# A change to a kernel

A Trainium2 kernel in Tile for eight cores. Each change is traced through the code before it is run; then its result is given, and at the end why.

## The inputs

From the reference program:

~~~python
D_MODEL = 1024
BATCH = 1
SEQ = 512
DEPTH = 2
GRID_W = 64
CTX_LEN = 256
A_HEADS = 4
A_HD = 64
A_WIDTH = A_HEADS * 2 * A_HD
B_HEADS = 8
B_HD = 64
B_WIDTH = B_HEADS * B_HD
B_DECAY_RANK = 64
B_ICL_RANK = 64
B_GATE_RANK = 128
C_WIDTH = 512
N_BRANCH = 3
IN_SIZES = (A_WIDTH, A_WIDTH, A_WIDTH,
            B_WIDTH, B_WIDTH, B_WIDTH,
            B_DECAY_RANK, B_ICL_RANK, B_GATE_RANK,
            C_WIDTH, C_WIDTH, C_WIDTH,
            N_BRANCH * D_MODEL)
N_IN = 3 * A_WIDTH + 3 * B_WIDTH + B_DECAY_RANK + B_ICL_RANK + B_GATE_RANK + 3 * C_WIDTH + N_BRANCH * D_MODEL
N_EXPERTS = 16
EXPERT_FF = 1024
CAPACITY_FACTOR = 2
ROPE_THETA = 10000.0
Q_BLOCK = 128
NORM_EPS = 1e-6
GN_EPS = 64e-5
kernel_name = "hybrid_diffusion_trunk"
~~~

The reference program's inputs, by name, type and shape, before any split over the cores:

~~~text
x: bfloat16 [1, 512, 1024]
c: bfloat16 [1, 1024]
ctx: bfloat16 [1, 256, 1024]
c_ctx: bfloat16 [1024]
norm1_g: bfloat16 [2, 1024]
norm2_g: bfloat16 [2, 1024]
ada_w: bfloat16 [2, 1024, 6144]
ada_b: bfloat16 [2, 6144]
w_in: bfloat16 [2, 1024, 7936]
q_norm_g: bfloat16 [2, 64]
k_norm_g: bfloat16 [2, 64]
diff_lambda: bfloat16 [2, 4, 64]
diff_subln_g: bfloat16 [2, 128]
rwkv_conv_w: bfloat16 [2, 3, 1536]
rwkv_w0: bfloat16 [2, 2, 512]
rwkv_w_up: bfloat16 [2, 2, 64, 512]
rwkv_a0: bfloat16 [2, 2, 512]
rwkv_a_up: bfloat16 [2, 2, 64, 512]
rwkv_g_up: bfloat16 [2, 128, 512]
rwkv_k_k: bfloat16 [2, 512]
rwkv_k_a: bfloat16 [2, 512]
rwkv_r_k: bfloat16 [2, 8, 64]
rwkv_ln_g: bfloat16 [2, 512]
rwkv_ln_b: bfloat16 [2, 512]
conv_w: bfloat16 [2, 3, 512]
w_branch: bfloat16 [2, 3, 512, 1024]
w_out: bfloat16 [2, 1024, 1024]
router_w: bfloat16 [2, 1024, 16]
exp_w1: bfloat16 [2, 16, 1024, 1024]
exp_w3: bfloat16 [2, 16, 1024, 1024]
exp_w2: bfloat16 [2, 16, 1024, 1024]
~~~

## The kernel

This version passes the check below. Parts that the changes do not touch are left out, as marked.

~~~python
import contextlib
import math
import numpy as np
from concourse import bass, mybir
from concourse.kernels.custom_comms import mesh
ALL = ("core_a", "core_b", "hbm")
BF = mybir.dt.bfloat16
F16 = mybir.dt.float16
F32 = mybir.dt.float32
FR = mybir.dt.float32r
ACT = mybir.ActivationFunctionType
ALU = mybir.AluOpType
AX = mybir.AxisListType
G8 = [list(range(8))]
# ... lines 15 to 35 left out
    }
def _consts():
    c = {}
    p = np.arange(128)
    j = p[:, None]
    t = p[None, :]
    dd = j // 64
    jj = j % 64
# ... lines 44 to 50 stand in the diff
        w = 1 << i
        blk = (jj // (2 * w)) == (tt // (2 * w))
        jo, to = (jj // w) % 2, (tt // w) % 2
        lv[:, i] = blk & np.where(dd == 0, (jo == 0) & (to == 1), (jo == 1) & (to == 0))
    lv[:, 0] *= -1.0
    c["levels"] = lv.astype(np.float16)
    same = (j // 64) == (t // 64)
    si = np.where(same, (j <= t) - 0.5, 0.0)
    sx = np.where(same, (j < t) - 0.5, 0.0)
    c["tri"] = np.stack([np.concatenate([si, sx], 1), np.concatenate([sx, si], 1)], 1).astype(np.float32)
    c["ramp"] = np.stack([np.concatenate([si.sum(0), sx.sum(0)]), np.concatenate([sx.sum(0), si.sum(0)])]).astype(np.float16)
    c["rsel"] = np.stack([np.arange(128) < 64, np.arange(128) >= 64]).astype(np.float16)
    pr = np.zeros((128, 2, 2, 64), np.float32)
    for q in range(64):
        pr[q, 0, :, q] = 1
        pr[64 + q, 1, :, q] = 1
    c["prk"] = pr.reshape(128, 256)
    c["cen"] = np.concatenate([np.eye(64) - 1.0 / 64] * 2, 0).astype(np.float32)
    c["id16"] = np.eye(128, dtype=np.float16)
    c["id32"] = np.eye(128, dtype=np.float32)
    c["i2"] = np.concatenate([np.eye(64), np.eye(64)], 0).astype(np.float32)
    rows = 512 // 64
    half = 32
    inv = np.power(10000.0, -np.arange(0, half, 2, dtype=np.float32) / half).astype(np.float32)
    r = np.repeat(np.arange(rows, dtype=np.float32), 64)
    col = np.tile(np.arange(64, dtype=np.float32), rows)
    ang = np.concatenate([r[:, None] * inv, col[:, None] * inv], -1).astype(np.float32)
    cs = np.stack([np.cos(ang), np.sin(ang)], 1).astype(np.float32)
    own = np.zeros((8, 96, 2, 32), np.float32)
# ... lines 80 to 82 left out
    io = np.zeros((2, 2, 64), np.float32)
    for i, n in enumerate((512, 256)):
        sl = np.arange(64)
        io[i, 0] = n - 1 - sl
        io[i, 1] = n - 1 - 2 * sl
    c["iota"] = np.broadcast_to(io, (128, 2, 2, 64)).copy()
    fac = np.zeros((8, 96), np.float32)
    for k in range(8):
        fac[k, :64] = 1.0 - (64 * k + np.arange(64)) * 2.0 ** -23
        fac[k, 64:] = 1.0 - (32 * k + np.arange(32)) * 2.0 ** -23
    c["fac"] = fac
    sg = np.ones((128, 2), np.float32) * (-0.5 * math.exp(-0.5))
# ... lines 95 to 97 left out
    for nm, keys in (("pk32", ("iota", "sgn", "prk", "cen", "i2")), ("pk16", ("id16", "masks", "levels"))):
        c[nm] = np.concatenate([c[k].reshape(128, -1) for k in keys], 1)
        c[nm + "_at"] = {}
        o = 0
        for k in keys:
            n = c[k].reshape(128, -1).shape[1]
            c[nm + "_at"][k] = (o, n, c[k].shape)
# ... lines 105 to 107 left out
NLAT, NCTX = 512, 256
EXPH = math.exp(-0.5)
def kernel(tc, ins, outs):
    K(tc, ins, outs).run()
class K:
    def __init__(self, tc, ins, outs):
        self.tc, self.nc, self.ins, self.outs = tc, tc.nc, ins, outs
        self.n = 0
        self.pp = None
    def ps(self, shape=(128, 512), dt=F32):
        self.n += 1
        pool = self.pp or (self.ppr if self.n % 8 < 5 else self.ppa)
        return pool.tile(list(shape), dt, name=f"ps{self.n}", tag="ps")
    def mm(self, out, lhsT, rhs, start=True, stop=True):
        self.last_mm = self.nc.tensor.matmul(out, lhsT, rhs, start=start, stop=stop)
        return self.last_mm
    def tr(self, out, in_):
        k = in_.shape[0]
        idn = self.id16 if in_.dtype == F16 else (self.idb if in_.dtype == BF else self.id32)
        self.nc.tensor.transpose(out, in_, idn[0:k, 0:k])
    def tt(self, out, a, b, op, eng=None):
        return (eng or self.nc.vector).tensor_tensor(out, a, b, op)
    def ts(self, out, a, s1, s2=None, op0=ALU.mult, op1=None, eng=None):
        eng = eng or self.nc.vector
        if op1 is None:
            return eng.tensor_scalar(out, a, s1, None, op0)
        return eng.tensor_scalar(out, a, s1, s2, op0, op1)
    def stt(self, out, a, s, b, op0, op1):
        self.nc.vector.scalar_tensor_tensor(out, a, s, b, op0, op1)
    def act(self, out, in_, f=ACT.Copy, **kw):
        return self.nc.scalar.activation(out, in_, f, **kw)
    def run(self):
        nc, tc = self.nc, self.tc
        with (
            tc.sbuf_pool(name="cst", bufs=1) as self.cp,
            tc.sbuf_pool(name="wts", bufs=1) as self.wp,
            tc.sbuf_pool(name="xp", bufs=1) as self.xp,
            tc.psum_pool(name="pr", bufs=5) as self.ppr,
            tc.psum_pool(name="pa", bufs=3) as self.ppa,
        ):
            self.pid = nc.partition_id()
            self.right = contextlib.ExitStack()
            wq = self.right.enter_context(tc.sbuf_pool(name="wq0", bufs=1, side="right", reuse_waits="tile"))
            with tc.sbuf_pool(name="st", bufs=1, side="right", reuse_waits="tile") as self.sp:
                self.E = []
                self.setup()
                self.W1 = self.load_first(0, wq)
                self.ada(0, self.aw)
                self.setup_late()
            for l in range(2):
                self.layer(l)
    def const(self, name, q=None):
        a = CST[name]
        dt0 = F16 if a.dtype == np.float16 else F32
        dr = self.nc.inline_tensor(a, name="c_" + name)
        t = self.cp.tile(list(a.shape), dt0, name="k_" + name)
        (q or self.nc.sync).dma_start(out=t[:], in_=dr[:])
        return t
    def setup(self):
# ... lines 167 to 169 left out
        nc.sync.dma_start(out=crow[0:8, :], in_=self.ins["c"].rearrange("o (k p) -> (o k) p", p=128))
        nc.sync.dma_start(out=crow[8:16, :], in_=self.ins["c_ctx"].rearrange("(k p) -> k p", p=128))
        nc.sync.dma_start(out=rows[0:12, :], in_=self.ins["ada_b"].rearrange("l (k p) -> (l k) p", p=128))
        nc.sync.dma_start(out=rows[12:28, :], in_=self.ins["norm1_g"].rearrange("l (k p) -> (l k) p", p=128))
        nc.sync.dma_start(out=rows[28:44, :], in_=self.ins["norm2_g"].rearrange("l (k p) -> (l k) p", p=128))
        xt = self.sp.tile([96, 1024], BF, name="xt")
        nc.scalar.dma_start(out=xt[0:64, :], in_=self.ins["x"][0])
        nc.scalar.dma_start(out=xt[64:96, :], in_=self.ins["ctx"][0])
        self.id32 = self.const("id32", nc.scalar)
        aw = self.aw = self.sp.tile([128, 8, 768], BF, name="aw0")
        for h in range(2):
            (nc.sync if h else nc.scalar).dma_start(out=aw[:, 4 * h:4 * h + 4], in_=self.ins["ada_w"][0, 512 * h:512 * h + 512].rearrange("(k p) f -> p k f", p=128))
        self.idb = self.cp.tile([128, 128], BF, name="idb")
        self.idr = self.cp.tile([128, 128], FR, name="idr")
        nc.vector.tensor_copy(self.idr[:], self.id32[:])
        nc.vector.tensor_copy(self.idb[:], self.id32[:])
        self.zero = self.cp.tile([128, 64], F32, name="zero")
        nc.gpsimd.memset(self.zero[:], 0.0)
# ... lines 188 to 192 left out
        one = self.cp.tile([128, 128], F32, name="one")
# ... lines 194 to 215 left out
    def setup_late(self):
        nc = self.nc
        self.i2h = self.cp.tile([128, 64], F16, name="i2h")
# ... lines 219 to 223 left out
        for nm in ("pk16", "pk32"):
# ... lines 225 to 259 left out
        for nm, src in (("A1", sc1[:, 0]), ("S1", v[:, 0]), ("G1", v[:, 2]), ("A2", sc1[:, 1]), ("S2", v[:, 3]), ("G2", v[:, 5])):
# ... lines 261 to 265 left out
    def par(self, out, in_, l, nm, op, nt=96, eng=None):
# ... lines 267 to 272 left out
    def norm(self, pool, nt, l, A, S, nm, keep=False, xn=None, h=None):
# ... lines 274 to 291 left out
        ms = pool.tile([nt, 2], F32, name="ms" + nm)
        self.ts(ms[:], p[:], 1.0 / 1024, 1e-6, ALU.mult, ALU.add)
        rs = pool.tile([nt, 1], F32, name="rs" + nm)
# ... lines 295 to 314 left out
    def load_first(self, l, wq):
        nc, ins, wp, pid = self.nc, self.ins, self.wp, self.pid
        win = ins["w_in"][l]
        W = {}
# ... lines 319 to 331 left out
        W["qk"] = wq.tile([128, 8, 1024], BF, name=f"w_qk{l}", tag="ew")
# ... lines 333 to 338 left out
    def small_loads(self, l, W):
        nc, ins, wp, pid = self.nc, self.ins, self.wp, self.pid
# ... lines 341 to 343 left out
        two = lambda x: x.unsqueeze(1).to_broadcast([x.shape[0], 2, 64])
# ... lines 345 to 353 left out
        for i, nm in enumerate(("q_norm_g", "k_norm_g")):
# ... lines 355 to 369 left out
    def prep(self, l, W):
        nc, wp = self.nc, self.wp
        tab = W["tab"] = wp.tile([96, 2, 4, 32], F32, name="w_tab")
# ... lines 373 to 400 left out
    def lam(self, l, W):
# ... lines 402 to 406 left out
        ls = wp.tile([128, 4], F32, name="w_ls")
# ... lines 408 to 412 left out
    def load_weights(self, l, W, after, first):
        nc, ins, wp = self.nc, self.ins, self.wp
        pid, hd, cols = self.pid, self.hid_e, self.cols
# ... lines 416 to 429 left out
        W.update(v=wv, cx=cx, gt=gt)
# ... lines 431 to 434 left out
        for i, nm in ((1, "wbb"), (2, "wbc")):
# ... lines 436 to 444 left out
    def open_right(self, l, i, bufs):
        st = self.right if i == 0 else self.right1
        self.ewp = st.enter_context(self.tc.sbuf_pool(name=f"ew{l}{i}", bufs=bufs, side="right", reuse_waits="tile"))
    def load_early(self, l):
        nc = self.nc
        self.right = contextlib.ExitStack()
# ... lines 451 to 461 left out
    def load_ew(self, ew, l, e, nm, after=None):
# ... lines 463 to 472 left out
        for nm in ("exp_w1", "exp_w3"):
# ... lines 474 to 481 left out
    def layer(self, l):
        tc, nc = self.tc, self.nc
        need = l == 0
        nt = 96 if need else 64
        W = self.W1
        with tc.sbuf_pool(name=f"mx{l}", bufs=1, reuse_waits="tile") as mx:
# ... lines 488 to 492 left out
            with tc.sbuf_pool(name=f"at{l}", bufs=1, reuse_waits="tile") as ap:
# ... lines 494 to 497 left out
            self.merge(l, W, need, self.ew["wo"])
        with tc.sbuf_pool(name=f"mo{l}", bufs=1, reuse_waits="tile") as mo:
            self.moe(mo, l, W, self.ew, nt)
        self.right1.close()
        if l == 1:
            self.right.close()
    def front(self, ap, l, W):
# ... lines 505 to 507 left out
        with tc.sbuf_pool(name=f"nm{l}", bufs=1, reuse_waits="tile") as pool:
# ... lines 509 to 513 left out
            with tc.collective(replica_groups=G8, shared_outs=[d[:] for d, _ in pairs], sems=4) as cc:
                for i, (d, s_) in enumerate(pairs):
                    if i == 2:
# ... lines 517 to 521 left out
                        iac = self.act(sgt[:], p[:, 1, :], ACT.Tanh, scale=0.5)
                        idv = self.ts(lro[:, 1, :], sgt[:], 0.5, 0.5, ALU.mult, ALU.add)
                    cc.remote_dma_broadcast_einops(d[:], s_, remote_sem=cc.sems[i], repeat="R p k f -> S p k R f")
                for i, (d, _) in enumerate(pairs):
                    cc.wait_inc(cc.sems[i], 16, acquire=[d[:]])
            if True:
                nc.gpsimd.tensor_copy(W["qk"][0:1, 0:5:4, 0:1], lro[0:1, 1, 0:1].unsqueeze(1).to_broadcast([1, 2, 1]))
                self.load_qk(l, W)
            with tc.issue_after(imm.ins), tc.issue_after(iac.ins), tc.issue_after(idv.ins):
                if l == 0:
                    self.prep(l, W)
                self.load_weights(l, W, self.lrl[0:1, 0, 0, 0:1], lro[0:1, 1, 0:1])
                self.par(xn[:], xn[:], l, "S1", ALU.add, 96, eng=nc.gpsimd)
# ... lines 535 to 551 stand in the diff
        return self.hc[:, k].rearrange("p r t -> p (r t)")
    def proj(self, w, M=128, ctx=True):
        pl = self.ps((M, 512))
        for k in range(8):
            self.mm(pl[:], w[:, k, :], self.lat(k), k == 0, k == 7)
        pc = None
        if ctx:
            pc = self.ps((M, 256))
            for k in range(8):
                self.mm(pc[:], w[:, k, :], self.ctx(k), k == 0, k == 7)
        return pl, pc
    def qk_chain(self, ap, l, W):
        nc = self.nc
        def t_(nm, dt, shape, **kw):
            return ap.tile(list(shape), dt, name="q_" + nm, **kw)
        tab = W["tab"]
        snd = self.mx.tile([128, 8, 192], FR, name="q_snd", tag="ya")
        for i in range(2):
            sq, x, o = t_("sq", F32, (96, 8, 64)), t_("qn", F32, (96, 8, 64)), t_("o", FR, (96, 8, 64))
            ss, rs = t_("ss", F32, (96, 8), bufs=2), t_("rs", F32, (96, 8), bufs=2)
# ... lines 572 to 589 stand in the diff
            dst = snd[:, :, 96 * i:96 * i + 96].rearrange("p (h d) t -> p h d t", d=2)
            for d in range(2):
                self.act(dst[:, :, d], p[:])
        mesh.tile_mesh_alltoall_device(self.tc, self.qk[:], snd[:], replica_groups=G8)
        self.lam(l, W)
    def mixer(self, ap, l, W, need):
        nc, tc, mx = self.nc, self.tc, self.mx
        nt = 768 if need else 512
        self.yb = mx.tile([128, 4, nt], F16, name="yb_all")
        self.yc = mx.tile([128, 4, nt], F16, name="yc_all")
        self.xu = mx.tile([64, 772], FR, name="xu")
        self.gt16 = mx.tile([128, 3, 768], F16, name="gt16")
        with tc.sbuf_pool(name=f"rw{l}", bufs=1, reuse_waits="tile") as rp:
# ... lines 603 to 608 stand in the diff
            self.pp = self.ppr
            for i in self.rwkv(rp, close, l, W, need):
# ... lines 611 to 624 stand in the diff
                pass
            self.pp = self.ppr
            self.convb(ap, l, W, need)
            self.gates(l, W, need)
            self.pp = None
    def gates(self, l, W, need):
        for i in range(3):
            pl, pc = self.proj(W["gt"][:, :, i * 128:(i + 1) * 128], ctx=need)
            for p, o, n in ((pl, 0, 512),) + (((pc, 512, 256),) if need else ()):
                self.act(self.gt16[:, i, o:o + n], p[:, 0:n], ACT.Tanh, scale=0.5)
    def pads(self, rp):
        nc = self.nc
        z3 = self.zero[:].unsqueeze(1).to_broadcast([128, 12, 64])
        self.xrk = self.mx.tile([128, 772], FR, name="xrk", tag="xrk")
        self.xv = rp.tile([64, 772], F16, name="xv")
        for x in (self.xrk, self.xv, self.xu):
            n = x.shape[0]
            for o in (0, 513, 771):
                w = 2 if o == 513 else 1
                nc.gpsimd.tensor_copy(x[:, o:o + w], self.zero[0:n, 0:w])
        th = rp.tile([128, 2, 6, 128], FR, name="thfr", tag="A6")
# ... lines 646 to 648 left out
    def pads2(self, ra):
        nc = self.nc
        self.btb = ra.tile([128, 12, 128], FR, name="btb")
        self.ktb = ra.tile([128, 12, 128], FR, name="ktb")
        z3 = self.zero[:].unsqueeze(1).to_broadcast([128, 12, 64])
        lo, hi = slice(0, 64), slice(64, 128)
        for x in (self.btb, self.ktb):
            nc.gpsimd.tensor_copy(x[lo, :, 64:128], z3[lo])
            nc.gpsimd.tensor_copy(x[hi, :, 0:64], z3[hi])
    def rwkv(self, rp, close, l, W, need):
        nc = self.nc
        pv, pd = W["pv"], W["pd"]
        lo, hi = slice(0, 64), slice(64, 128)
        dsl = (lo, hi)
        ncs = 12 if need else 8
        halves = ((0, 512, 1), (512, 256, 515))
        outh = halves if need else halves[:1]
        lrs = (self.lrl, self.lrc)
        c12 = lambda x: x[:].rearrange("p (c t) -> p c t", c=12)
# ... lines 668 to 675 stand in the diff
        ta = t_("ta", tag="q0")
        for lr, (o, n, _) in zip(lrs, halves):
            p = self.ps((128, n))
            self.mm(p[:], W["up"][hi, :], lr[hi, 0].rearrange("p r t -> p (r t)"))
            self.act(ta[:, o:o + n], p[:], ACT.Tanh, scale=0.5, bias=pd[:, 1:2])
        for lr, b0, nb in ((self.lrl, 0, 4), (self.lrc, 4, 2)):
            p = self.ps((128, nb, 128))
            wl = lr[lo, 0].rearrange("p r t -> p (r t)")
            for b in range(nb):
                self.mm(p[:, b, :], wl[:, b * 128:(b + 1) * 128], W["up"][lo, :], True, False)
                self.mm(p[:, b, :], self.one16[:], W["w0"][:], False, True)
            self.act(self.thf[:, b0:b0 + nb, 0:64], p[:, :, 0:64], ACT.Tanh, scale=0.5)
            self.act(self.thr[:, b0:b0 + nb, 64:128], p[:, :, 64:128], ACT.Tanh, scale=0.5)
        PK, PR = [], []
        for lst, w in ((PK, 1),):
            for o, n, x0 in halves:
                p = self.ps((128, n))
                for t in range(3):
                    self.mm(p[:], W["drk"][:, t, w * 128:(w + 1) * 128], self.xrk[:, x0 + t - 1:x0 + t - 1 + n], t == 0, t == 2)
                lst.append(p)
            if w == 1:
                sq = t_("sq", FR, tag="q1")
                for p, (o, n, _) in zip(PK, halves):
                    self.act(sq[:, o:o + n], p[:], ACT.Square, scale=pv[:, 11:12])
        pl, pc = self.proj(W["vb"])
        self.bg = self.mx.tile([64, 768 if need else 512], F32, name="bg")
        self.last_vb = self.last_mm
        for p, (o, n, x0) in zip((pl, pc), halves):
            iv = nc.vector.tensor_copy(self.xv[:, x0:x0 + n], p[lo])
            if need or o == 0:
                ib = self.act(self.bg[:, o:o + n], p[hi])
        pk = self.ps((128, 6, 2))
        for c in range(6):
            self.mm(pk[:, c, :], sq[lo, c * 128:(c + 1) * 128], self.onr[lo, 0:2])
        kn, kr = t_("kn", F32, (128, 6)), t_("kr", F32, (128, 6))
        self.ts(kn[:], pk[:, :, 0], 1e-24, None, ALU.max)
        self.tt(kr[:], kn[:], self.mhalf[:, 0:6], ALU.pow, eng=nc.gpsimd)
        fk, kk = t_("fk", tag="q2"), t_("kk", tag="q4")
        kd = fk
        self.ts(fk[:], ta[:], pd[:, 2:3], pd[:, 3:4], ALU.mult, ALU.add, eng=nc.gpsimd)
        for p, (o, n, _) in zip(PK, halves):
            self.ts(kk[:, o:o + n], p[:], pv[:, 11:12])
            self.tt(kd[:, o:o + n], fk[:, o:o + n], p[:], ALU.mult)
        self.stage1 = (self.last_vb, iv, ib, self.last_pad)
        er, ei, ex = t_("er", tag="q5"), t_("ei", tag="q6"), t_("ex", tag="q7")
        for g in range(3):
# ... lines 722 to 728 left out
            o = slice(g * 256, g * 256 + 256)
            v2 = lambda x: x[:, o].rearrange("p (a b) -> p a b", a=2)
            self.act(v2(er), p[:, :, 0, :], ACT.Exp, scale=self.sgn[:, 0:1])
            self.act(v2(ex), p[:, :, 1, :], ACT.Exp, scale=self.sgn[:, 0:1])
            self.act(v2(ei), p[:, :, 0, :], ACT.Exp, scale=self.sgn[:, 1:2])
        for o, n, x0 in halves:
            p = self.ps((128, n))
            for t in range(3):
                self.mm(p[:], W["drk"][:, t, 0:128], self.xrk[:, x0 + t - 1:x0 + t - 1 + n], t == 0, t == 2)
            PR.append(p)
        KR = t_("KR", FR, (128, 12, 2, 64), tag="KR")
        rkk = t_("rkk", F16)
        for p, (o, n, _) in zip(PR, halves):
            cs = slice(o // 64, (o + n) // 64)
            p3 = p[:].rearrange("p (c t) -> p c t", t=64)
            self.tt(KR[:, cs, 1, :], p3, c12(er)[:, cs], ALU.mult)
            self.tt(rkk[:, o:o + n], p[:], kd[:, o:o + n], ALU.mult)
        for c0, n in ((0, 4), (4, 2)):
            p = self.ps((128, n, 128))
            for c in range(c0, c0 + n):
                self.mm(p[:, c - c0, :], kr[:, c:c + 1].to_broadcast([128, 128]), self.id32[:])
            o = slice(c0 * 128, (c0 + n) * 128)
            self.tt(kk[:, o], kk[:, o], fl(p[:]), ALU.mult)
        b = ta
        self.stt(b[:], ta[:], 1.0, kk[:], ALU.add, ALU.mult)
# ... lines 754 to 760 stand in the diff
        nc.gpsimd.tensor_copy(eh[lo], c12(er)[lo, :, 63])
        nc.gpsimd.tensor_copy(eh[hi], c12(er)[hi, :, 0])
        self.tt(E[:], eh[:], eh[:], ALU.mult, eng=nc.gpsimd)
# ... lines 764 to 775 stand in the diff
            p = self.ps((128, n, 64))
            for c in range(c0, c0 + n):
                x0 = 1 + c * 64 if c < 8 else 515 + (c - 8) * 64
                for d, s in enumerate(dsl):
                    for t in range(3):
                        self.mm(p[s, c - c0, :], self.xv[:, x0 + t - 1:x0 + t + 63], W["dvc"][:, t], t == 0, t == 2)
            self.act(vt[:, c0:c0 + n, :], p[:])
        A = t_("A", F16, (128, 12, 4, 64), tag="A6")
        mb = self.masks[:].rearrange("p a b -> p (a b)").unsqueeze(1).to_broadcast([128, 2, 256])
        for g in range(6):
            p = self.ps((128, 2, 256))
            for i in range(2):
                c = 2 * g + i
                kr_ = KR[:, c].rearrange("p a b -> p (a b)")
                self.mm(p[:, i, 0:128], self.btb[:, c, :], kr_)
                self.mm(p[:, i, 128:256], self.ktb[:, c, :], kr_)
            self.tt(A[:, 2 * g:2 * g + 2].rearrange("p c a b -> p c (a b)"), p[:], mb, ALU.mult)
        yield "z"
# ... lines 794 to 805 stand in the diff
                if c // 6 == f[1]:
                    for s in dsl:
                        f[0](p[s, c % 6, :], s, c)
        for g in range(2):
            p = self.ps((128, 6, 64))
            each(p, (lambda o, s, c: self.mm(o, Z[s, c, :], self.i2h[s, :]), g))
            self.act(T[:, gs[g], :], p[:])
# ... lines 813 to 822 stand in the diff
                self.act(X[:, gs[g], :], p[:], ACT.Copy, scale=-1.0)
            for g in range(2):
                p = self.ps((128, 6, 64))
                each(p, (lambda o, s, c: self.mm(o, X[s, c, :], Z[s, c, :]), g))
                self.tt(Zn[:, gs[g], :], Z[:, gs[g], :], p[:], ALU.add)
                if Tn is not None:
                    p = self.ps((128, 6, 64))
                    for c in range(6 * g, 6 * g + 6):
                        for s in dsl:
                            self.mm(p[s, c % 6, :], self.i2h[s, :], T[s, c, :], True, False)
                        for s in dsl:
                            self.mm(p[s, c % 6, :], Z[s, c, :], X[s, c, :], False, True)
                    self.act(Tn[:, gs[g], :], p[:])
            Z, T = Zn, Tn
            yield
        RN, BK, WU = (t_(nm, F16, (128, 12, 128), tag=q) for nm, q in (("RN", "q0"), ("BK", "q2"), ("WU", "q4")))
        for g in range(3):
            cr = slice(4 * g, 4 * g + 4)
            p, q, w = (self.ps((128, 4, 128)) for _ in range(3))
            for c in range(4 * g, 4 * g + 4):
                for s in dsl:
                    self.mm(p[s, c % 4, 0:64], kkh[s, c, :], self.i2h[s, :])
                for s in dsl:
# ... lines 846 to 852 stand in the diff
                for s in dsl:
                    self.mm(w[s, c % 4, :], Z[s, c, :], RN[s, c, :])
            nc.vector.tensor_copy(WU[:, cr], w[:])
        DE = t_("DE", F32, (128, 12, 64), tag="q1")
        for c in range(12):
            self.act(DE[:, c, :], self.i2[:], ACT.Copy, scale=E[:, c:c + 1])
        self.tt(rh[:], KR[:, :, 1, :].bitcast(F32), ehb, ALU.mult, eng=nc.gpsimd)
        yield
        close()
        order = ([8, 9, 10, 11, 0, 1, 2, 3, 4, 5, 6, 7], list(range(11, -1, -1)))
        pos = tuple({c: i for i, c in enumerate(o)} for o in order)
        late = t_("late", F16, (128, 4, 12, 64), tag="KR")
        GT, H = late[:, 0], t_("H", F32, (128, 12, 64), tag="q5")
        for g, (i0, n) in enumerate(((0, 8), (8, 3))):
            pg, ph = self.ps((128, n, 64)), self.ps((128, n, 64))
            for i in range(i0, i0 + n):
                for d, s in enumerate(dsl):
                    c = order[d][i]
                    self.mm(pg[s, i - i0, :], WU[s, c, 0:64], BK[s, c, 0:64])
                for d, s in enumerate(dsl):
                    c = order[d][i]
                    self.mm(ph[s, i - i0, :], BK[s, c, 0:64], WU[s, c, 64:128], True, False)
                for d, s in enumerate(dsl):
                    c = order[d][i]
                    self.mm(ph[s, i - i0, :], BK[s, c, 64:128], vt[s, c, :], False, True)
            for c0, p0, m in ((8, 0, 4), (0, 4, 7)):
                a0, a1 = max(p0, i0), min(p0 + m, i0 + n)
                if a0 < a1:
                    cc = c0 + a0 - p0
                    self.tt(GT[lo, a0:a1, :], pg[lo, a0 - i0:a1 - i0, :], DE[lo, cc:cc + a1 - a0, :], ALU.add)
            e0 = 11 - i0
            self.tt(GT[hi, i0:i0 + n, :], pg[hi], DE[hi, e0 - n + 1:e0 + 1, :][:, ::-1, :], ALU.add)
            self.act(H[:, i0:i0 + n, :], ph[:])
        M = late[:, 1]
# ... lines 887 to 889 left out
        segs = ((0, 8), (8, 4)) if need else ((0, 8),)
# ... lines 891 to 921 left out
        bv, gg, t2 = (t_(nm, F32, (64, 768), tag=q) for nm, q in (("bv", "q7"), ("gg", "q0"), ("t2", "q1")))
# ... lines 923 to 936 left out
        for (c0, n), p in zip(segs, Yp):
            cr = slice(c0, c0 + n)
            self.tt(Yn[:, cr], p[:], rr[:, cr].unsqueeze(2).to_broadcast([128, n, 64]), ALU.mult)
            q = self.ps((64, n, 64))
            for c in range(c0, c0 + n):
                self.mm(q[:, c - c0, :], Yn[:, c, :], self.i2h[:])
            o = slice(c0 * 64, (c0 + n) * 64)
            self.stt(t2[:, o], fl(q[:]), pv[lo, 9:10], t2[:, o], ALU.mult, ALU.add)
            self.tt(yb[:, o], t2[:, o], gg[:, o], ALU.mult)
        self.packed_ag(self.yb, yb[:, 0:ncs * 64])
        yield
    def packed_ag(self, dst, src):
        mesh.tile_mesh_einops_device(self.tc, dst[:], src, repeat="R (q b) f -> S (R q) b f", sizes={"q": 16}, replica_groups=G8)
    def convb(self, ap, l, W, need):
        lo, hi = slice(0, 64), slice(64, 128)
        pl, pc = self.proj(W["cx"], ctx=need)
        cg = ap.tile([64, 768], F32, name="c_cg", tag="c_cg")
        yc = ap.tile([64, 768], F16, name="c_y", tag="c_y")
        segs = ((pl, 0, 512, 1),) + (((pc, 512, 256, 515),) if need else ())
        for p, o, n, x0 in segs:
            self.act(cg[:, o:o + n], p[lo, 0:n])
            self.tt(self.xu[:, x0:x0 + n], p[hi, 0:n], cg[:, o:o + n], ALU.mult)
        for _, o, n, x0 in segs:
# ... lines 960 to 962 left out
            self.tt(yc[:, o:o + n], p[lo], self.bg[:, o:o + n], ALU.mult)
        nt = 768 if need else 512
        self.packed_ag(self.yc, yc[:, 0:nt])
    def attn(self, ap, l, W, need):
        nc = self.nc
        def t_(nm, dt=F32, shape=(128, 768), **kw):
            return ap.tile(list(shape), dt, name="a_" + nm, **kw)
        nq = 3 if need else 2
        v16 = t_("v16", F16, (128, 6, 128))
        for b0, n in ((0, 4), (4, 2)):
            p = self.ps((128, n, 128))
            for b in range(n):
                for k in range(8):
                    lt = self.lat(k) if b0 == 0 else self.ctx(k)
                    self.mm(p[:, b, :], lt[:, b * 128:(b + 1) * 128], W["v"][:, k, :], k == 0, k == 7)
            self.act(v16[:, b0:b0 + n, :], p[:])
        qT = t_("qT", FR, (128, 3, 128))
        hs = bass.ds(self.half * 4, 4)
        nc.vector.tensor_copy(qT[:, 0:2, :].rearrange("p a (r t) -> p (a r) t", r=2), self.qk[:, hs, 0:64])
# ... lines 982 to 1040 stand in the diff
        nt = 96 if need else 64
        with tc.sbuf_pool(name=f"mg{l}", bufs=1, reuse_waits="tile") as gp:
            m = gp.tile([128, 768], F32, name="m")
            t1 = gp.tile([128, 768], F32, name="t1")
            m16 = gp.tile([128, 8, nt], F16, name="m16")
            for o, n, tok in ((0, 512, 64),) + (((512, 256, 32),) if need else ()):
                for i in range(3):
                    p = self.ps((128, n))
                    if i == 0:
                        for hd in range(4):
                            if o == 0:
                                rhs = self.ya[:, 2 * hd:2 * hd + 2, 0:256]
                            else:
                                rhs = self.ya[:, 2 * hd:2 * hd + 2, 256:384]
                            self.mm(p[:].rearrange("p (a t) -> p a t", a=2), W["wba"][:, hd, :], rhs, hd == 0, hd == 3)
# ... lines 1056 to 1059 left out
                    dst = m if i == 0 else t1
                    self.stt(dst[:, o:o + n], self.gt16[:, i, o:o + n], 1.0, p[:], ALU.add, ALU.mult)
                    if i == 1:
                        self.tt(m[:, o:o + n], m[:, o:o + n], t1[:, o:o + n], ALU.add)
                    if i == 2:
                        so = 0 if o == 0 else 64
                        self.tt(m16[:, :, so:so + tok], m[:, o:o + n].rearrange("p (r t) -> p r t", r=8), t1[:, o:o + n].rearrange("p (r t) -> p r t", r=8), ALU.add)
# ... lines 1067 to 1069 left out
            t2 = gp.tile([128, 8, nt], F32, name="t2")
            for hb in range(2):
# ... lines 1072 to 1076 left out
                sl = slice(hb * 4, hb * 4 + 4)
# ... lines 1078 to 1080 left out
    def norm2(self, fr, l, nt, W):
        h, xn = self.norm(fr, nt, l, "A2", "S2", "2", keep=True)
        lo = fr.tile([128, 8, nt], F16, name="h2lo")
# ... lines 1084 to 1089 left out
    def moe(self, mo, l, W, ew, nt):
        nc, tc = self.nc, self.tc
        need = nt > 64
        nb = 6 if need else 4
        def t_(nm, dt, shape, **kw):
            return mo.tile(list(shape), dt, name="m_" + nm, **kw)
        fl = lambda x: x.rearrange("p a b -> p (a b)")
        segs = [(0, 4, 64, 0, 512)] + ([(4, 2, 32, 64, 256)] if need else [])
        OT = [t_(f"OT{i}", F16, (2 * s, n)) for i, (_, _, s, _, n) in enumerate(segs)]
        xin = t_("xin", F16, (128, 8, 2, nt))
        with tc.sbuf_pool(name=f"mf{l}", bufs=1, reuse_waits="tile") as fr:
# ... lines 1101 to 1103 left out
            st = f_("st", F32, (nt, 4))
# ... lines 1105 to 1122 left out
            with tc.collective(replica_groups=G8, shared_outs=[kall[:], hall[:]], sems=2 * ns) as cc:
                for j, (dst, src) in enumerate(((kall, key), (hall, ht))):
                    for i, (b0, n, *_) in enumerate(segs):
                        cc.remote_dma_broadcast_einops(dst[:, b0:b0 + n], src[rows[i], :], remote_sem=cc.sems[2 * i + j], repeat=PAT, sizes={"q": 16})
                for j, dst in enumerate((kall, hall)):
                    for i, (b0, n, *_) in enumerate(segs):
                        cc.wait_inc(cc.sems[2 * i + j], 16, acquire=[dst[:, b0:b0 + n]])
# ... lines 1130 to 1169 left out
        for e in range(2):
            hd = t_(f"hid{e}", F16, (128, 8, nt))
            for hb in range(2):
                pp = []
# ... lines 1174 to 1200 left out
        with tc.sbuf_pool(name=f"mb{l}", bufs=1, reuse_waits="tile") as bk:
            snds = [bk.tile([128, 8, 4, nt], F16, name=f"snd{hb}") for hb in range(2)]
            rcvs = [bk.tile([128, 8, 4 * nt], F16, name=f"rcv{hb}") for hb in range(2)]
            with tc.collective(replica_groups=G8, shared_outs=[r[:] for r in rcvs], sems=2) as cc:
                for hb in range(2):
# ... lines 1206 to 1217 left out
                    cc.remote_dma_broadcast_einops(rcvs[hb][:], snd[:].rearrange("p r d t -> p r (d t)"), remote_sem=cc.sems[hb], rearrange="R P S F -> S P R F")
# ... lines 1219 to 1226 left out
            for hb, rcv in enumerate(rcvs):
# ... lines 1228 to 1230 left out
                t2 = bk.tile([128, 4, nt], F32, name=f"t2{hb}")
# ... lines 1232 to 1248 left out
~~~

## The check

Each version is built for the chip and then run in the instruction-level simulator with its race detector on. The run must end, and the outputs must be finite and agree with the reference within bounds. A version can fail by a data race, a semaphore race, a deadlock, NaN or inf, wrong values, a read of memory that it has not written, or a refusal by the build. The simulator fills memory that was never written with NaN and refuses most reads of bytes that still belong to an earlier tile. Tile gives a tile its slot at its first write; tiles of one tag take their slots in the order in which the code first writes them, while other ready work may be reordered; a deadlock over slots is found when the kernel is built.

## Change 1, to the kernel above

~~~diff
--- before.py
+++ after.py
@@ -44,7 +44,7 @@
     tt = np.arange(64)[None, :]
     strict = np.where(dd == 0, tt > jj, tt < jj).astype(np.float32)
     incl = np.where(dd == 0, tt >= jj, tt <= jj).astype(np.float32)
-    mk = np.stack([0.5 * strict, 0.5 * incl, strict, incl], 1)
+    mk = np.stack([strict, incl, strict, incl], 1)
     c["masks"] = np.ascontiguousarray(mk).astype(np.float16)
     lv = np.zeros((128, 6, 64), np.float32)
     for i in range(6):
@@ -535,17 +535,12 @@
                 self.lo = ap.tile([128, 8, 96], F16, name="q_lo")
                 self.tt(self.lo[:], xn[:], h[:], ALU.subtract)
             self.qk = self.mx.tile([128, 8, 192], FR, name="qk")
-    def qk_mm(self, W):
-        self.pp = self.ppa
-        self.pqk = []
-        for i in range(2):
-            p = self.ps((96, 512))
-            for n, x in enumerate((self.h, self.lo)):
-                for k in range(8):
-                    self.mm(p[:], x[:, k, :], W["qk"][:, k, i * 512:i * 512 + 512], n == 0 and k == 0, n == 1 and k == 7)
-            self.pqk.append(p)
-        self.pp = self.ppr
-        self.right.close()
+    def qk_mm(self, W, i):
+        p = self.ps((96, 512))
+        for n, x in enumerate((self.h, self.lo)):
+            for k in range(8):
+                self.mm(p[:], x[:, k, :], W["qk"][:, k, i * 512:i * 512 + 512], n == 0 and k == 0, n == 1 and k == 7)
+        self.pqk = (self.pqk if i else []) + [p]
     def lat(self, k):
         return self.hl[:, k].rearrange("p r t -> p (r t)")
     def ctx(self, k):
@@ -572,18 +567,18 @@
             t1, t2, t3, t4 = (t_(f"t{j}", F32, (96, 8, 32)) for j in range(4))
             p = self.pqk[i]
             self.act(sq[:].rearrange("p a b -> p (a b)"), p[:], ACT.Square)
+            self.act(x[:].rearrange("p a b -> p (a b)"), p[:])
             nc.vector.tensor_reduce(ss[:], sq[:], AX.X, ALU.add)
             self.ts(ss[:], ss[:], 1.0 / 64, 1e-6, ALU.mult, ALU.add)
+            tb = lambda j: tab[:, i, j].unsqueeze(1).to_broadcast([96, 8, 32])
+            self.tt(t2[:], x[:, :, 32:64], tb(1), ALU.mult, eng=nc.gpsimd)
+            self.tt(t1[:], x[:, :, 0:32], tb(0), ALU.mult)
+            self.tt(t4[:], x[:, :, 0:32], tb(3), ALU.mult, eng=nc.gpsimd)
+            self.tt(t3[:], x[:, :, 32:64], tb(2), ALU.mult)
             self.tt(rs[:], ss[:], self.mhalf[0:96, 0:8], ALU.pow, eng=nc.gpsimd)
-            for hd in range(8):
-                self.act(x[:, hd, :], p[:, 64 * hd:64 * hd + 64], ACT.Copy, scale=rs[:, hd:hd + 1])
-            tb = lambda j: tab[:, i, j].unsqueeze(1).to_broadcast([96, 8, 32])
-            self.tt(t1[:], x[:, :, 0:32], tb(0), ALU.mult)
-            self.tt(t2[:], x[:, :, 32:64], tb(1), ALU.mult, eng=nc.gpsimd)
-            self.tt(t3[:], x[:, :, 32:64], tb(2), ALU.mult)
-            self.tt(t4[:], x[:, :, 0:32], tb(3), ALU.mult, eng=nc.gpsimd)
-            self.tt(o[:, :, 0:32], t1[:], t2[:], ALU.subtract)
-            self.tt(o[:, :, 32:64], t3[:], t4[:], ALU.add)
+            self.tt(x[:, :, 0:32], t1[:], t2[:], ALU.subtract)
+            self.tt(x[:, :, 32:64], t3[:], t4[:], ALU.add)
+            self.tt(o[:], x[:], rs[:].unsqueeze(2).to_broadcast([96, 8, 64]), ALU.mult, eng=nc.gpsimd)
             p = self.ps((128, 4, 96))
             for hd in range(4):
                 self.mm(p[:, hd, :], o[:, 2 * hd:2 * hd + 2, :].rearrange("p a b -> p (a b)"), self.idr[0:96, 0:96])
@@ -603,6 +598,7 @@
             st = contextlib.ExitStack()
             def close():
                 st.close()
+                self.right.close()
                 self.load_early(l)
             self.pads(rp)
             self.pads2(st.enter_context(tc.sbuf_pool(name=f"rb{l}", bufs=1, reuse_waits="tile")))
@@ -611,14 +607,13 @@
                 with contextlib.ExitStack() as od:
                     for x in self.stage1:
                         od.enter_context(tc.issue_after(x.ins))
+                    self.pp = self.ppa
                     if i == "q":
-                        if True:
-                            self.qk_mm(W)
-                        self.ra = st.enter_context(tc.sbuf_pool(name=f"ra{l}", bufs=1, reuse_waits="tile"))
+                        self.qk_mm(W, 0)
                     if i == "z":
-                        self.pp = self.ppa
+                        self.qk_mm(W, 1)
                         self.qk_chain(ap, l, W)
-                        self.pp = self.ppr
+                    self.pp = self.ppr
             self.pp = self.ppa
             self.ya = mx.tile([128, 8, 384], F16, name="ya_all", tag="ya")
             for _ in self.attn(ap, l, W, need):
@@ -668,8 +663,6 @@
         fl = lambda x: x.rearrange("p a b -> p (a b)")
         def t_(nm, dt=F32, shape=(128, 768), **kw):
             return rp.tile(list(shape), dt, name="r_" + nm, **kw)
-        def u_(nm, dt=F32, shape=(128, 768), **kw):
-            return self.ra.tile(list(shape), dt, name="r_" + nm, **kw)
         pl, pc = self.proj(W["rk"])
         for p, (o, n, x0) in zip((pl, pc), halves):
             self.act(self.xrk[:, x0:x0 + n], p[:])
@@ -754,7 +747,7 @@
         self.tt(KR[:, :, 0, :], c12(kk), c12(ex), ALU.mult)
         yield "q"
         for d, s in enumerate(dsl):
-            self.tt(self.btb[s, :, 64 * d:64 * d + 64], c12(b)[s], c12(ei)[s], ALU.mult)
+            self.stt(self.btb[s, :, 64 * d:64 * d + 64], c12(b)[s], 0.5, c12(ei)[s], ALU.mult, ALU.mult)
         for d, s in enumerate(dsl):
             self.tt(self.ktb[s, :, 64 * d:64 * d + 64], c12(kd)[s], c12(ei)[s], ALU.mult, eng=nc.gpsimd)
         eh, E = t_("eh", F32, (128, 12)), t_("E", F32, (128, 12))
@@ -764,12 +757,11 @@
         ehb = eh[:].unsqueeze(2).to_broadcast([128, 12, 64])
         kkh, rh = t_("kkh", F16, (128, 12, 64)), t_("rh", F32, (128, 12, 64))
         i2b = self.i2[:].unsqueeze(1).to_broadcast([128, 12, 64])
-        DGf, DB = self.mx.tile([128, 772], FR, name="DG", tag="xrk"), u_("DB", FR, (128, 12, 64))
+        DGf = self.mx.tile([128, 772], FR, name="DG", tag="xrk")
         DG = DGf[:, 0:768].rearrange("p (c t) -> p c t", c=12)
         self.tt(kkh[:], KR[:, :, 0, :].bitcast(F32), ehb, ALU.mult, eng=nc.gpsimd)
         for c in range(12):
             self.act(DG[:, c, :], self.i2[:], ACT.Copy, scale=eh[:, c:c + 1])
-        self.act(fl(DB[:]), DGf[:, 0:768].bitcast(F32), ACT.Copy, scale=0.5)
         yield "v"
         vt = t_("vt", F16, (128, 12, 64))
         for c0, n in ((0, 8), (8, 4)):
@@ -794,12 +786,13 @@
         def lvl(i):
             return self.levels[:, i, :].unsqueeze(1).to_broadcast([128, 12, 64])
         Aab = A[:, :, 0, :]
-        Z = u_("Z", F16, (128, 12, 64), bufs=2)
-        self.tt(Z[:], Aab, lvl(0), ALU.mult)
-        self.tt(Z[:], Z[:], self.i2h[:].unsqueeze(1).to_broadcast([128, 12, 64]), ALU.add)
-        LT = [None] + [u_(f"LT{i}", F16, (128, 12, 64), tag="LT", bufs=2) for i in range(1, 6)]
-        self.tt(LT[1][:], Aab, lvl(1), ALU.mult)
-        T = u_("T", F16, (128, 12, 64), bufs=2)
+        Zs, Ls, Xs, Ts = (t_(nm, F16, (128, 2, 12, 64), tag=q) for nm, q in (("Z", "q7"), ("LT", "q6"), ("X", "q5"), ("T", "q4")))
+        Z = Zs[:, 0]
+        self.tt(Z, Aab, lvl(0), ALU.mult)
+        self.tt(Z, Z, self.i2h[:].unsqueeze(1).to_broadcast([128, 12, 64]), ALU.add)
+        LT = [Ls[:, i % 2] for i in range(6)]
+        self.tt(LT[1], Aab, lvl(1), ALU.mult)
+        T = Ts[:, 0]
         gs = (slice(0, 6), slice(6, 12))
         def each(p, f):
             for c in range(12):
@@ -813,10 +806,9 @@
         yield "t"
         for lev in range(1, 6):
             if lev < 5:
-                self.tt(LT[lev + 1][:], Aab, lvl(lev + 1), ALU.mult)
-            X = u_("X", F16, (128, 12, 64), bufs=2)
-            Zn = u_("Z", F16, (128, 12, 64), bufs=2)
-            Tn = u_("T", F16, (128, 12, 64), bufs=2) if lev < 5 else None
+                self.tt(LT[lev + 1], Aab, lvl(lev + 1), ALU.mult)
+            X, Zn = Xs[:, lev % 2], Zs[:, lev % 2]
+            Tn = Ts[:, lev % 2] if lev < 5 else None
             for g in range(2):
                 p = self.ps((128, 6, 64))
                 each(p, (lambda o, s, c: self.mm(o, LT[lev][s, c, :], T[s, c, :]), g))
@@ -846,7 +838,7 @@
                     self.mm(p[s, c % 4, 64:128], A[s, c, 2, :], vt[s, c, :])
             self.act(RN[:, cr], p[:], ACT.Copy, scale=-1.0)
             for c in range(4 * g, 4 * g + 4):
-                self.mm(q[:, c % 4, 0:64], self.btb[:, c, :], DB[:, c, :])
+                self.mm(q[:, c % 4, 0:64], self.btb[:, c, :], DG[:, c, :])
                 self.mm(q[:, c % 4, 64:128], self.ktb[:, c, :], DG[:, c, :])
             self.act(BK[:, cr], q[:])
             for c in range(4 * g, 4 * g + 4):
@@ -982,59 +974,81 @@
         if need:
             nc.vector.tensor_copy(qT[:, 2, :].rearrange("p (r t) -> p r t", r=4), self.qk[:, hs, 64:96])
         ya = t_("ya", F16, (128, 384))
-        yield
-        for qb in range(nq):
-            segs = [(0, 4), (4, 2)] if qb < 2 else [(4, 2)]
-            nk = 6 if qb < 2 else 2
-            k0 = 0 if qb < 2 else 4
-            P, dg = [], []
+        Wm, wTs, r0s = {}, {}, {}
+        def scores(qb):
+            lat = qb < 2
+            nk = 6 if lat else 2
+            k0 = 6 - nk
+            mx = t_("mx", F32, (128, 2, 2), bufs=2)
+            S = []
+            if lat:
+                for m in range(2):
+                    ms = slice(64 * m, 64 * m + 64)
+                    p = self.ps((128, 512))
+                    self.mm(p[:].rearrange("p (r t) -> p r t", r=8), qT[ms, qb, :], self.qk[ms, :, 96:160])
+                    nc.vector.tensor_reduce(mx[:, m, 0:1], p[:], AX.X, ALU.max)
+                    S.append(p)
+            pc = self.ps((128, 2, 256))
             for m in range(2):
                 ms = slice(64 * m, 64 * m + 64)
-                mxs = t_("mxs", F32, (128, 4), bufs=2)
-                pss = []
-                for i, (b0, n) in enumerate(segs):
-                    p = self.ps((128, n * 128))
-                    kT = self.qk[ms, :, 96:160] if b0 == 0 else self.qk[ms, :, 160:192]
-                    self.mm(p[:].rearrange("p (r t) -> p r t", r=8), qT[ms, qb, :], kT)
-                    nc.vector.tensor_reduce(mxs[:, i:i + 1], p[:], AX.X, ALU.max)
-                    pss.append(p)
-                if len(segs) == 2:
-                    self.tt(mxs[:, 0:1], mxs[:, 0:1], mxs[:, 1:2], ALU.max)
-                self.ts(mxs[:, 2:3], mxs[:, 0:1], -0.125)
-                Pm = t_("P", F16, (128, 6, 128), bufs=2)
-                l2 = t_("l2", F32, (128, 4), bufs=4)
-                for i, (b0, n) in enumerate(segs):
-                    self.act(Pm[:, b0:b0 + n, :].rearrange("p a b -> p (a b)"), pss[i][:], ACT.Exp, scale=0.125, bias=mxs[:, 2:3], accum_out=l2[:, i:i + 1])
-                if len(segs) == 2:
-                    self.tt(l2[:, 0:1], l2[:, 0:1], l2[:, 1:2], ALU.add)
-                nc.vector.reciprocal(l2[:, 2:3], l2[:, 0:1])
-                if m == 1:
-                    self.tt(l2[:, 2:3], l2[:, 2:3], W["nlam"], ALU.mult)
-                D = t_("D", F16, (128, 128), bufs=2)
-                self.ts(D[:], self.id16[:], l2[:, 2:3])
-                P.append(Pm)
-                dg.append(D)
-            wT = t_("wT", F16, (128, 6, 128), bufs=2)
-            for b0, n in segs:
-                p = self.ps((128, n, 128))
-                for b in range(b0, b0 + n):
-                    self.mm(p[:, b - b0, :], P[0][:, b, :], dg[0][:], True, False)
-                    self.mm(p[:, b - b0, :], P[1][:, b, :], dg[1][:], False, True)
-                self.act(wT[:, b0:b0 + n, :], p[:])
+                self.mm(pc[:, m].rearrange("p (r t) -> p r t", r=8), qT[ms, qb, :], self.qk[ms, :, 160:192])
+            nc.vector.tensor_reduce(mx[:, :, 1], pc[:], AX.X, ALU.max)
+            nm = t_("nm", F32, (128, 2), bufs=2)
+            if lat:
+                self.tt(nm[:], mx[:, :, 0], mx[:, :, 1], ALU.max)
+                self.ts(nm[:], nm[:], -0.125)
+            else:
+                self.ts(nm[:], mx[:, :, 1], -0.125)
+            P = t_("P", F16, (128, 2, 6, 128), bufs=2)
+            ls = t_("ls", F32, (128, 2, 2), bufs=2)
+            for m in range(2):
+                if lat:
+                    self.act(P[:, m, 0:4].rearrange("p a b -> p (a b)"), S[m][:], ACT.Exp, scale=0.125, bias=nm[:, m:m + 1], accum_out=ls[:, m, 0:1])
+            for m in range(2):
+                self.act(P[:, m, 4:6].rearrange("p a b -> p (a b)"), pc[:, m], ACT.Exp, scale=0.125, bias=nm[:, m:m + 1], accum_out=ls[:, m, 1:2])
+            l, r = t_("l", F32, (128, 2), bufs=2), t_("r", F32, (128, 2), bufs=3)
+            if lat:
+                self.tt(l[:], ls[:, :, 0], ls[:, :, 1], ALU.add)
+            else:
+                nc.vector.tensor_copy(l[:], ls[:, :, 1])
+            nc.vector.reciprocal(r[:], l[:])
+            c = t_("c", F32, (128, 1), bufs=2)
+            self.stt(c[:], l[:, 0:1], W["nlam"], r[:, 1:2], ALU.mult, ALU.mult)
+            w = t_("w", F16, (128, 6, 128), bufs=2)
+            self.stt(w[:, k0:6], P[:, 1, k0:6], c[:], P[:, 0, k0:6], ALU.mult, ALU.add)
+            Wm[qb], r0s[qb] = w, r
+        def turn(qb):
+            nk = 6 if qb < 2 else 2
+            p = self.ps((128, nk, 128), F16)
+            for i in range(nk):
+                self.tr(p[:, i, :], Wm[qb][:, 6 - nk + i, :])
+            wTs[qb] = t_("wT", F16, (128, 6, 128), bufs=2)
+            self.act(wTs[qb][:, 6 - nk:6], p[:])
+        def value(qb):
+            nk = 6 if qb < 2 else 2
+            r0 = r0s[qb][:, 0:1]
             p = self.ps((128, 128))
-            for i in range(nk):
-                self.mm(p[:], wT[:, k0 + i, :], v16[:, k0 + i, :], i == 0, i == nk - 1)
-            o1 = t_("o1", F32, (128, 128), bufs=2)
+            for i in range(6 - nk, 6):
+                self.mm(p[:], wTs[qb][:, i, :], v16[:, i, :], i == 6 - nk, i == 5)
+            o1 = t_("o1", F32, (128, 128))
             so = t_("so", F32, (128, 2), bufs=2)
-            self.act(o1[:], p[:], ACT.Square, accum_out=so[:, 0:1])
+            self.act(o1[:], p[:], ACT.Square, scale=r0, accum_out=so[:, 0:1])
             self.ts(so[:, 0:1], so[:, 0:1], 1.0 / 128, 1e-6, ALU.mult, ALU.add)
             self.tt(so[:, 1:2], so[:, 0:1], self.mhalf[:, 0:1], ALU.pow, eng=nc.gpsimd)
+            self.tt(so[:, 1:2], so[:, 1:2], r0, ALU.mult, eng=nc.gpsimd)
             on = t_("on", F16, (128, 128), bufs=2)
             self.act(on[:], p[:], ACT.Copy, scale=so[:, 1:2])
             pt = self.ps((128, 128), F16)
             self.tr(pt[:], on[:])
             self.ts(ya[:, qb * 128:(qb + 1) * 128], pt[:], W["pd"][:, 4:5])
-            yield
+        for qb in range(nq + 1):
+            if qb < nq:
+                scores(qb)
+            if qb:
+                value(qb - 1)
+            if qb < nq:
+                turn(qb)
+        yield
         mesh.tile_mesh_allgather_device(self.tc, self.ya[:, :, 0:nq * 128], ya[:, 0:nq * 128], "R p f -> S p R f", replica_groups=G8)
     def merge(self, l, W, need, wo):
         nc, tc = self.nc, self.tc
~~~

### Trace

1. Hunks in diff order.
- Masks: the 0.5 leaves columns 0 and 1 of `mk`.
- `qk_mm`: takes `i`, makes one (96,512) PSUM tile per call, no longer closes `self.right`.
- `qk_chain`: raw PSUM copy to `x`, rotation, then scaling by `rs` into `o` on GpSimd.
- `close()`: now closes `self.right`.
- Mixer: `qk_mm(W, 0)` at "q", `qk_mm(W, 1)` at "z", both from `ppa`; pool `ra` is gone.
- rwkv: `btb` takes the 0.5; `DB` removed; Z, LT, X, T become halves of tiles tagged q7, q6, q5, q4; BK uses `DG`.
- attn: rewritten as `scores`, `turn`, `value`, with a shared `pc` bank.

2. Is the 0.5 conserved? The old A blocks 0 and 1 were btb times KR times 0.5; now `stt(btb, c12(b), 0.5, c12(ei), mult, mult)` carries it and the mask is 1. The old BK first half was btb times 0.5·DG; now it is (0.5·btb) times DG. Blocks 2 and 3 use `ktb`, unchanged. Halving is exact. The stt inputs share the quadrant start of `s`, so no mixed-quadrant pair arises.

3. Do the new tags collide? Z, LT, X and T are 2·12·64·2 = 3072 bytes, equal to a 768-element fp32 tile.
- q7: `ex`, last read in KR[:, :, 0]; then Z; then `bv`.
- q6: `ei`, last read in the btb and ktb products; then LT.
- q5: `er`, last read in the `eh` copies; then X; then `H` after `close()`.
- q4: `kk`, last read in KR and `b`; then T; then `WU`.

Every old last read precedes the new first write in code order, so slot order has no cycle.

4. Level loop by hand.
- lev 1: writes LT[2] = Ls 0; reads Ls 1 and T = Ts 0; writes Xs 1, Zs 1 and Ts 1.
- lev 3: reads Ls 1, Ts 0 and Zs 0; writes half 1 of Xs, Zs and Ts, and Ls 0.
- lev 5: reads Ls 1 and Ts 0 (written at lev 4); `Tn` is None; Z ends as Zs 1.

Source and target halves always differ, and overwriting LT[lev-1] is an ordinary tracked write-after-read. `WU` reads only Z and RN. This closes.

5. Does `W["qk"]` survive to "z"? `close()` is called after the level loop, long after "z", and only there `self.right.close()` precedes `load_early`. Both layers meet "q" and then "z". `self.pqk` is made by `[] + [p]` at i = 0 and extended at i = 1. `stage1` is assigned before the "q" yield, so its issue edges point backwards. Where `self.h` is allocated is left out; `self.lo` is in `ap`.

6. `ppa` slots in the chain: `pqk[0]` takes slot 0 at "q", `pqk[1]` slot 1, and the (128,4,96) tile of i = 0 slot 2. The i = 1 tile needs a slot after slot 0, freed by the Square and Copy of `pqk[0]`. rwkv draws from `ppr` meanwhile. No cycle.

7. Chain arithmetic: t1 to t4 all read raw `x`, then `x` is rewritten from them, and `o = x * rs` per head. Rotation is linear per head, so the scale may come last. `o` is (96,8,64) and `rs` broadcasts to it. GpSimd touches SBUF only here. Correct.

8. attn values. With nlam = −λ, c = nlam·l0/l1 and w = P0 + c·P1, so r0·w equals P0/l0 − λP1/l1. `Square` uses scale r0, and `so[:, 1:2]` is multiplied by r0 before `on`. The epsilon meets the correct scale. For qb = 2, `mx[:, :, 0]`, `ls[:, :, 0]` and P[:, :, 0:4] are neither written nor read; w covers 4:6 and `turn` reads 4 and 5. No unwritten read.

9. attn slots: `scores` needs S[0], S[1] and pc together, exactly three `ppa` slots. `value(qb-1)` takes two as the Exps free them; `turn(qb)` takes one of 6·128·2 = 1536 bytes, inside a bank. `r` with three buffers outlives its one-trip lag. The P, w and wT reuse is two trips back. At qb = nq only `value(nq-1)` runs. No deadlock. The f16 transposes have even, aligned unit-step runs, so each element lands at its own address.

10. Space: `ap` gains 3072 for P and 3072 for w, and loses 512 for D and 512 for o1, with small vectors adding about 0.2 KiB. `ra` loses 15,360 bytes, while the 16,384-byte `wq` stays until `close()`. The total cannot be formed from the printed lines.

11. What shares the `pc` bank? `pc = self.ps((128, 2, 256))` is 2·256·4 = 2048 bytes, one full bank. The writes are, for m = 0, `self.mm(pc[:, 0]..., qT[0:64, qb, :], self.qk[0:64, :, 160:192])` and, for m = 1, the same with partitions 64:128 into `pc[:, 1]`. Both outputs cover 128 partitions, all four quadrants. The columns 0:256 and 256:512 are disjoint, and neither accumulates, so the second start flag clearing bits is harmless to the data.

12. Are those two writes ordered in time? The operand start partitions 0 and 64 with K = 64 put them in different row tiles. The Trainium skill's TensorE page says matmuls in distinct row groups run concurrently, starting about 4 ns apart. At 256 columns each, the streams overlap almost wholly. The PSUM page says different row tiles may not write one bank at the same time, that software must order them, and that measured cases raise `PSUM_COLLISION` from four fp32 columns upwards.

13. Does anything separate them? Tile gives two TensorE instructions queue order only, which does not hold across row tiles. The matmuls are adjacent in the `for m in range(2)` loop, with no consumer between; the reduce over `pc[:]` follows both. The removed code called `self.ps` inside the m loop, giving each row tile its own bank.

14. Does a printed line close it another way? The rwkv pairs write `p[s, ...]` from row tile `s`, so their quadrants are disjoint. The new S tiles are one bank per m. Only `pc` mixes row tiles over the same quadrants, on every qb: 0, 1 and, in layer 0, 2. Nothing closes the suspicion.

15. Weighing: the algebra, tags, levels and slot counts hold. Space is open but has no shown overflow. The `pc` bank conflict is present on every trip and is the first fault expected, provided the detector follows concurrent row tiles. The forecast is a PSUM bank conflict between the two context-score matmuls.

Verdict before the run: it fails with a data race (chance of passing: 41 in 100).

### Result

The version failed with a data race.

~~~text
concourse.bass_interp.WorkerRaceCondition: Worker process crashed during simulation: 1 (exit code 1), 2 (exit code 1), 3 (exit code 1), 4 (exit code 1), 5 (exit code 1), 6 (exit code 1), 7 (exit code 1), 8 (exit code 1)
Worker 1 raised bass_rust.PsumBankConflict: PSUM bank conflict (core 0): PE WRITE(ps108_1877) and the earlier PE WRITE(ps108_1877) both use PSUM bank 6, partitions 0-31, and nothing orders them: the earlier instruction is PE instruction #1902 and engine PE is only synchronized with PE instructions through #1895. PSUM collision: two Tensor Engine matmuls from different row tiles (stationary operands at SBUF partitions 0 and 64, tiling mode 64x128) write the same PSUM bank quadrant (partitions 0-127 and 0-127) without ordering. The PE array runs different row tiles of one tiling mode concurrentl [cut]
Prior Instruction I-1878 :  PE Matmult wait:S[Activation_88]>=97 out=[dt.float32@ps108_1877_set:[[512, 128], [1, 256]]] in=[dt.float32r@qk_425_set+160:[[1536, 64], [192, 8], [1, 32]], dt.float32r@a_qT_1866_set:[[384, 64], [1, 128]]] start_tensor_calc=True stop_tensor_calc=True tile_size=(64, 128) tile_position=(0, 0)  layer=timed_kernel
Current Instruction I-1879 :  PE Matmult out=[dt.float32@ps108_1877_set+256:[[512, 128], [1, 256]]] in=[dt.float32r@qk_425_set+98464:[[1536, 64], [192, 8], [1, 32]], dt.float32r@a_qT_1866_set+24576:[[384, 64], [1, 128]]] start_tensor_calc=True stop_tensor_calc=True tile_size=(64, 128) tile_position=(64, 0)  layer=timed_kernel
Prior Instruction Traceback:
File "kernel.py", line 111, in kernel
K(tc, ins, outs).run()
File "kernel.py", line 158, in run
self.layer(l)
File "kernel.py", line 495, in layer
self.mixer(ap, l, W, need)
File "kernel.py", l
~~~

## Trying a fix

Steps 11 to 13 found this fault: I-1878 and I-1879 are the m = 0 and m = 1 writes of `pc` (ps108_1877, bank 6) from SBUF partitions 0 and 64. A reduce between them supplies the order; separate tiles would need a fourth `ppa` slot before `nm`.

~~~diff
--- before.py
+++ after.py
@@ -993,5 +993,5 @@
                 ms = slice(64 * m, 64 * m + 64)
                 self.mm(pc[:, m].rearrange("p (r t) -> p r t", r=8), qT[ms, qb, :], self.qk[ms, :, 160:192])
-            nc.vector.tensor_reduce(mx[:, :, 1], pc[:], AX.X, ALU.max)
+                nc.vector.tensor_reduce(mx[:, m, 1:2], pc[:, m], AX.X, ALU.max)
             nm = t_("nm", F32, (128, 2), bufs=2)
             if lat:
~~~

Tile orders accesses by two engines to one bank of a tensor, so the m = 1 matmul waits for the m = 0 reduce, which waited for the first matmul. Both maxima keep their places in `mx`, and three `ppa` slots still suffice. The risk is a wait omitted for disjoint columns, or a later value or race fault that this crash hid. The other printed row-tile pairs use separate quadrants or tiles, so a pass is likelier. Chance of passing: 83 in 100.

The patched version passed the check.

The pass bears out that the reduce between the writes of `pc` orders them; the patched version was not run on a chip. The patch cures the fault and adds no slot. It gives up the overlap of the two context-score matmuls and the single reduce over `pc[:]`. Another place to mend is the m loop itself: with its own `nm` and Exps per m, each m could have its own context tile within three slots.

## Why change 1 failed

The PSUM page of the Trainium skill gives the rule: different row tiles may not write one bank at once, and software must order them; disjoint columns do not help. In the passing kernel `p = self.ps((128, n * 128))` stood inside the m loop, so each row tile had its own bank. The fault is real on a chip too: the skill reports error 1004 for such writes from four fp32 columns up, and here there are 256.

The trace in hindsight. Steps 11 to 13 decided it: the size of the bank, the two row tiles, and the lack of any ordering beyond the queue.

Step 14 says "The rwkv pairs write `p[s, ...]` from row tile `s`". That is false for the `vt` matmuls: `self.xv` is `[64, 772]`, so both halves of `p[s, c - c0, :]` come from row tile 0. Its conclusion survives, since the two halves share one row tile and still fall in different quadrants.

The failing version reached simulation, so the space left open in step 10 and the slot cycles ruled out in steps 3, 6 and 9 did not stop the build. The patched version ran to the end with outputs within bounds, which agrees with the values worked out in steps 2, 7 and 8. Step 5 left `self.h` open because its allocation is not printed; the pass shows no fault there.

To carry over. When a change packs several matmul outputs into one PSUM tile, compare the start partitions and heights of their stationary operands: outputs from different row tiles of one tiling mode over the same quadrants need separate banks or an order between the writes, even if their columns are disjoint. Another engine's access to that bank gives such an order when it waits for the first write and the second write waits for it.
